# A change to a kernel

A Trainium2 kernel in raw Bass. Each change is traced through the code before it is run; then its result is given, and at the end why.

## The inputs

From the reference program:

~~~python
D_MODEL = 1024
BATCH = 1
SEQ = 256
DEPTH = 2
N_MIXERS = 2
SB_HEADS = 16
SB_HEAD_DIM = D_MODEL // SB_HEADS
SB_BLOCK = 128
RET_HEADS = 4
RET_QK_DIM = D_MODEL // RET_HEADS
RET_V_DIM = 2 * D_MODEL // RET_HEADS
RET_CHUNK = 128
ROPE_BASE = 10000.0
MLP_HIDDEN = 4 * D_MODEL
RMS_EPS = 1e-6
GN_EPS = 1e-6
N_SB_LAYERS = (DEPTH + N_MIXERS - 1) // N_MIXERS
N_RET_LAYERS = DEPTH // N_MIXERS
F32 = jnp.float32
N_A_LAYERS = DEPTH // 2
N_B_LAYERS = DEPTH - N_A_LAYERS
EPS = 1e-6
NEG_INF = -1e30
ROPE_THETA = 10000.0
GLA_HEADS = 4
GLA_DK = D_MODEL // (2 * GLA_HEADS)
GLA_DV = D_MODEL // GLA_HEADS
GLA_GATE_RANK = 16
GLA_TAU = 16.0
GLA_CHUNK = 64
GLA_IN = 2 * GLA_HEADS * GLA_DK + 2 * GLA_HEADS * GLA_DV + GLA_GATE_RANK
NSA_HEADS = 16
NSA_KV_HEADS = 4
NSA_GROUP = NSA_HEADS // NSA_KV_HEADS
NSA_HEAD_DIM = D_MODEL // NSA_HEADS
CMP_BLOCK = 32
CMP_STRIDE = 16
CMP_HIDDEN = 4 * NSA_HEAD_DIM
SEL_BLOCK = 64
SEL_TOPK = 16
WINDOW = 512
NSA_QCHUNK = 32
FFN_DIM = 2816
def setup_inputs(seed=0):
    out = dict(first_inputs(seed))
    for name, value in second_inputs(seed + 1).items():
        if name != "x":
            out[name + "_2"] = value
    return out
def setup_inputs(seed=0):
    import zlib
    import numpy as np
    out = dict(_drawn_inputs(seed))
    spreads = {}
    factors = {'norm_ffn_2': 3.129,
     'gla_norm_2': 4.837,
     'kv_norm_2': 8.0,
     'cmp_pe_k_2': 64.0,
     'cmp_pe_v_2': 64.0,
     'ffn_conv_b_2': 3.095,
     'norm_final_2': 8.678}
    for name, (base, spread) in spreads.items():
        noise = np.random.default_rng([zlib.crc32(name.encode()), seed]).standard_normal(out[name].shape)
        drawn = base * np.exp(spread * noise) if base else spread * noise
        out[name] = __import__('jax').numpy.asarray(drawn.astype(out[name].dtype))
    for name, factor in factors.items():
        out[name] = (out[name] * factor).astype(out[name].dtype)
    return out
~~~

## The kernel

This version passes the check below. Parts that the changes do not touch are left out, as marked.

~~~python
import numpy as np
import concourse.bass as bass
from concourse import mybir
F32 = mybir.dt.float32
F32R = mybir.dt.float32r
I32 = mybir.dt.int32
ALU = mybir.AluOpType
ACT = mybir.ActivationFunctionType
AX = mybir.AxisListType
T = 256
D = 1024
P = 128
TT = T // P
KT = D // P
PIECE = 2048
HALF = PIECE // 2
RAW = 4
RING = 4
# ... lines 19 to 48 left out
G_SB = 0
G_MLP = (16, 80)
G_RET = 48
G_GLA = 112
G_FFN = (128, 179)
G_NSA = 161
G_END = 212
ARENA = 17408
def build(nc, ws, small, narrow, tables, decay, rows, x_in, out):
    from contextlib import ExitStack
    ctx = ExitStack()
    with ctx:
        def sb(name, shape, dt=F32):
            return ctx.enter_context(nc.sbuf_tensor(name, shape, dt))
        def sem(name):
            return ctx.enter_context(nc.semaphore(name))
        ring = sb("ring", [P, RAW, HALF])
        w_hi, w_lo = sb("w_hi", [P, RING, PIECE], F32R), sb("w_lo", [P, RING, PIECE], F32R)
        h = sb("h", [P, TT, D])
        x_hi, x_lo = sb("x_hi", [P, KT, T], F32R), sb("x_lo", [P, KT, T], F32R)
# ... lines 69 to 77 left out
        ps = ctx.enter_context(nc.psum_tensor("ps", [P, 8, 512], F32))
# ... lines 79 to 149 left out
        ns_kc = region(16128, NSA_KV, 2 * CMP)
        ns_hv = region(16256, 2, 2, P)
        ns_gate = region(16768, TT, 48)
        ns_m, ns_l, ns_f = (region(16960 + 16 * j, 4, 2, 2) for j in range(3))
        ns_cm, ns_cl = region(16896, TT, 16), region(16928, TT, 16)
        ns_xhf, ns_xlf = (x[:, :, :].rearrange("p a t -> p (a t)") for x in (x_hi, x_lo))
        ns_xh, ns_xl = (x[:, 0:1920].rearrange("p (i l n) -> p i l n", i=2, n=60) for x in (ns_xhf, ns_xlf))
        ns_cmp_at = ps[:, 4:6, 384:512]
        ns_o = ps[:, 6:8, 384:512]
# ... lines 159 to 165 stand in the diff
        done = sem("piece_done")
        n_ready = sem("narrow_split")
        ss_ready, ms_ready, rstd_ready = sem("sumsq_ready"), sem("meansq_ready"), sem("rstd_ready")
        xs_ready, xt_done = [sem(f"xs_ready{c}") for c in range(2)], sem("norm_transposed")
        fold_ready, out_gained = sem("rstd_folded"), sem("output_gained")
        scale_done, scale_ready = sem("token_scale_spread"), sem("token_scale_ready")
        gains_ready, ones_ready = sem("gains_ready"), sem("ones_ready")
        xT_hi, xT_lo = sem("xT_hi"), sem("xT_lo")
        h_ready = sem("h_ready")
# ... lines 175 to 186 left out
        class Hidden:
# ... lines 188 to 194 left out
            def tiles(self, c):
                n = 2 * self.dn
                return [n * (c % self.slots) + i for i in range(n)]
# ... lines 198 to 258 left out
        nsa_blocks_hi = sem("nsa_blocks_hi")
# ... lines 260 to 266 left out
        nsa_blocks = sem("nsa_blocks")
# ... lines 268 to 299 left out
        def _(sp):
            def x_half(t, c):
                v = slice(c * 512, (c + 1) * 512)
                sp.dma_start(h[:, t, v], x_in[t * P:(t + 1) * P, v]).then_inc(x_loaded[t][c], 16)
            def stream(q, turn=None):
                if turn is not None or q >= RAW:
                    sp.wait_ge(lo_ready, plus(q - RAW + 1, turn, RAW))
# ... lines 307 to 309 left out
                sp.dma_start(ring[:, q % RAW, :], src).then_inc(weights_in[q % RAW], 16)
# ... lines 311 to 324 left out
            for t in range(TT):
                for c in range(2):
                    v = slice(c * 512, (c + 1) * 512)
# ... lines 328 to 331 left out
        def _(pool):
# ... lines 333 to 350 left out
            for u in range(8):
# ... lines 352 to 355 left out
                gp.tensor_tensor(v[:, 0, :], a[:, 0:T], b[:, T:2 * T], ALU.subtract)
# ... lines 357 to 366 left out
            def gla_keys_(p, l):
# ... lines 368 to 374 left out
                b = slice(0, 1) if l == 7 else slice(None)
# ... lines 376 to 412 left out
            def ns_cos(u):
                pool.wait_ge(nsa_q_in, u + 1)
                v = slice(2 * u, 2 * u + 2)
# ... lines 416 to 429 left out
        def _(pe):
# ... lines 431 to 434 left out
            def turn_over(n, t, base=4, part=range(KT)):
                for k in part:
# ... lines 437 to 459 left out
            def split(g, e):
                pe.wait_ge(lo_ready, 2 * g + e + 1)
            def mm3(o, lh, ll, rh, rl, start, stop):
                mm(o, lh, rh, start=start, stop=False, skip_group_check=True)
                mm(o, lh, rl, start=False, stop=False, skip_group_check=True)
                return mm(o, ll, rh, start=False, stop=stop, skip_group_check=True)
            def transposed(g, b, first=None, mid=None, src=(x_hi, x_lo)):
                s = g % RING
                for j in range(2):
                    if j == 1 and mid is not None:
                        mid()
                    for k in range(KT):
                        if j == 0 and k % 4 == 0:
                            split(g, k // 4)
# ... lines 474 to 476 left out
                        r = mm3(ps[:, b, j * T:(j + 1) * T], w_hi[:, s, c:c + P], w_lo[:, s, c:c + P],
                                src[0][:, k, :], src[1][:, k, :], k == 0, k == KT - 1)
                r.then_inc(done, 1)
            def first_unit(g, b, n):
                s = g % RING
                for e in range(2):
                    for j in range(2):
                        if j == 0:
                            split(g, e)
                        for k in (lower, upper)[e]:
# ... lines 487 to 489 left out
                            r = mm3(ps[:, b, j * T:(j + 1) * T], w_hi[:, s, c:c + P], w_lo[:, s, c:c + P],
                                    x_hi[:, k, :], x_lo[:, k, :], (j, k) == (0, 0), k == KT - 1)
                        if (e, j) == (0, 0):
                            turn_over(n, 1, part=upper)
                r.then_inc(done, 1)
            def natural(g, banks, waits=(None, None), first=None, then=None):
                for e in range(2):
                    s = (g + e) % RING
                    for t in range(TT):
                        if e == 0 and waits[t] is not None:
                            pe.wait_ge(*waits[t])
                        for k in range(4):
                            if t == 0 and k % 2 == 0:
                                split(g + e, k // 2)
# ... lines 504 to 506 left out
                            r = mm3(ps[:, banks[t], :], x_hi[:, x, t * P:(t + 1) * P], x_lo[:, x, t * P:(t + 1) * P],
                                    w_hi[:, s, k * 512:(k + 1) * 512], w_lo[:, s, k * 512:(k + 1) * 512],
                                    x == 0, x == KT - 1)
                            if first is not None and (e, t, k) == (0, 0, 2):
                                turn_over(first, 1, part=upper)
                        if t == 1:
                            r.then_inc(done, 1)
                        if then is not None and (e, t) in then:
                            then[e, t]()
            def add(g, tiles, t, k, first, last, src=(y_hi, y_lo)):
                for j in (2 * t, 2 * t + 1):
                    s, c = g % RING, k * D + (j % 2) * 512
                    r = mm3(ps[:, j, :], src[0][:, tiles[k], t * P:(t + 1) * P], src[1][:, tiles[k], t * P:(t + 1) * P],
                            w_hi[:, s, c:c + 512], w_lo[:, s, c:c + 512], first and k == 0, last and k == 1)
                return r
            def accumulate(g, tiles, first, mid=None, src=(y_hi, y_lo), order=(0, 1), wait=None):
                for k in range(2):
                    if k == 1 and mid is not None:
                        mid()
                    split(g, k)
                    for t in order:
                        if wait is not None and (k, t) == (0, 0):
                            pe.wait_ge(*wait)
                        r = add(g, tiles, t, k, first, False, src)
                r.then_inc(done, 1)
            def close(pieces, n, waits={}, src=(y_hi, y_lo)):
                for i, (g, tiles) in enumerate(pieces):
                    for k in range(2):
                        split(g, k)
                        if (i, k) in waits:
                            pe.wait_ge(*waits[i, k])
                        r = add(g, tiles, 0, k, False, i == len(pieces) - 1, src)
                r.then_inc(quarter_done, 1)
                for c in range(2):
                    for i, (g, tiles) in enumerate(pieces):
                        end = i == len(pieces) - 1
                        for k in range(2):
                            at = k * D + c * 512
                            s = g % RING
                            r = mm3(ps[:, 2 + c, :], src[0][:, tiles[k], P:T], src[1][:, tiles[k], P:T],
                                    w_hi[:, s, at:at + 512], w_lo[:, s, at:at + 512], False, end and k == 1)
                            if c == 0 and end and k == 1:
                                r.then_inc(quarter_done, 1)
                            if c == 1 and k == 1:
                                r.then_inc(done, 1)
                            if n is None:
                                continue
                            if len(pieces) == 1:
                                if c == 0 and k == 1:
                                    turn_over(n, 0)
                                if c == 1 and k == 0:
                                    turn_over(n, 1, part=lower)
                            elif i == 0 and k == 1:
                                if c == 0:
                                    turn_over(n, 0)
                                else:
                                    turn_over(n, 1, part=lower)
            def hidden(n, st, freed, ready, following, at=0):
# ... lines 565 to 573 left out
                def down(c):
# ... lines 575 to 579 left out
                    pieces = [(st.down(c_) + i, st.tiles(c_)[2 * i:2 * i + 2])
# ... lines 581 to 584 left out
                    else:
                        for i, (g, tiles) in enumerate(pieces):
                            accumulate(g, tiles, c == 0 and i == 0)
# ... lines 588 to 592 left out
                                                src[:, t, (2 * g + k) * P:(2 * g + k + 1) * P], ident)
                return r
            pe.wait_ge(ones_ready, 1)
            for _ in range(10):
                mm(ps[:, 3, 0:P], ones[:, :], ones[:, :], start=True, stop=True, skip_group_check=True)
            pe.wait_ge(loaded, 16)
            turn_over(0, 0, part=lower)
            for _ in range(12):
                mm(ps[:, 3, 0:P], ones[:, :], ones[:, :], start=True, stop=True, skip_group_check=True)
# ... lines 602 to 614 stand in the diff
                quarter(0, 1)
                turn_over(0, 0, part=upper)
                quarter(1, 0)
                quarter(1, 1).then_inc(done, 1)
                turn_over(0, 1, part=upper)
                split(g + 1, 0)
                quarter(0, 2)
                quarter(1, 2)
                split(g + 1, 1)
                quarter(0, 3)
                quarter(1, 3).then_inc(done, 1)
            def sb_z_(p):
# ... lines 627 to 629 left out
                at = [(4 + 2 * (p % 2) + i, slice(64 * i, 64 * i + 64)) for i in range(2)]
# ... lines 631 to 655 left out
            sb_first(G_SB, (0, 1))
            transposed(G_SB + 2, 2)
            transposed(G_SB + 3, 3, mid=lambda: spread(0, 4))
            pe.wait_ge(sb_v_in, 1)
            transposed(G_SB + 4, 0, mid=lambda: sb_z_(0))
            pe.wait_ge(sb_v_in, 2)
            transposed(G_SB + 5, 1)
            sb_next(0)
            transposed(G_SB + 6, 2, mid=lambda: sb_av(0))
            sb_next(1)
            transposed(G_SB + 7, 3, mid=lambda: sb_av(1))
# ... lines 667 to 669 left out
            natural(G_SB + 8, (0, 1), ((sb_qk, 3), (sb_qk, 4)),
# ... lines 671 to 673 left out
            transposed(G_SB + 10, 2, mid=lambda: sb_av(4))
            sb_next(5)
            pe.wait_ge(sb_out_copied, 5)
            transposed(G_SB + 11, 4, mid=lambda: sb_av(5))
            pe.wait_ge(sb_qk, 7)
            pe.wait_ge(sb_v_in, 4)
            accumulate(G_SB + 12, (0, 1), True, mid=lambda: sb_z_(6))
            sb_z_(7)
            accumulate(G_SB + 13, (2, 3), False)
            sb_turn(6)
            for t in range(TT):
                for k in range(2):
                    if t == 0:
                        split(G_SB + 14, k)
                    pe.wait_ge(sb_out_copied, 6)
                    r = add(G_SB + 14, (4, 5), t, k, False, False)
# ... lines 690 to 692 left out
            r.then_inc(done, 1)
            sb_av(7)
            close([(G_SB + 15, (6, 7))], 1, {(0, 0): (sb_out_copied, 7), (0, 1): (sb_out_copied, 8)})
# ... lines 696 to 859 left out
                b, src = (4 + i, ns_k[:, i, :, :]) if i < 2 else (i % 2, ns_q[:, 2 * (i - 2):2 * (i - 2) + 2, :])
                mm(ps[:, b, :], swap, src, start=True, stop=True).then_inc(nsa_swapped, 1)
            def ns_first(i, e, mid=None):
                g = G_NSA + 7 + 2 * i + e
                s = g % RING
                pe.wait_ge(nsa_blocks, i + 1)
                for l in range(8):
                    if l == 4 and mid is not None:
                        mid()
# ... lines 869 to 875 stand in the diff
                for i in range(2):
                    pe.wait_ge(nsa_inner_hidden, i + 1)
                    for c in range(2):
                        r = nc.tensor.transpose(ps[:, 2 + i, 256 + c * 64:256 + c * 64 + 60],
                                                ns_pre[0:60, i, c * P:(c + 1) * P], ident[0:60, 0:60])
                    r.then_inc(nsa_hidden, 1)
            def ns_cmp_kv():
                pe.wait_ge(nsa_gelu, 3)
                for c in range(2):
# ... lines 885 to 909 left out
            def ns_qk(it):
# ... lines 911 to 921 left out
                for t in range(TT):
                    for i in range(2):
                        v = slice(64 * i, 64 * i + 64)
# ... lines 925 to 957 left out
            def ns_fill(halves=2):
                for _ in range(halves):
# ... lines 960 to 964 left out
                    if n % 4 == 0:
                        pe.wait_ge(nsa_oT_lo, n // 4 + 1)
                        split(G_NSA + 14 + i, k)
                    g, c, v = G_NSA + 14 + i, k * D + (j % 2) * 512, slice(t * P, (t + 1) * P)
                    r = mm3(ps[:, j, :], x_hi[:, 2 * i + k, v], x_lo[:, 2 * i + k, v],
                            w_hi[:, g % RING, c:c + 512], w_lo[:, g % RING, c:c + 512], i + k == 0, False)
                    if n % 8 == 7:
                        r.then_inc(done, 1)
# ... lines 973 to 1030 left out
        def _(act):
# ... lines 1032 to 1043 left out
            def hi_half(q):
                c = (q % 2) * HALF
                act.wait_ge(weights_in[q % RAW], 16 * (q // RAW + 1))
                A(w_hi[:, q // 2 % RING, c:c + HALF], ring[:, q % RAW, :], ACT.Copy).then_inc(hi_ready, 1)
            def hi(g):
                hi_half(2 * g)
                hi_half(2 * g + 1)
            def refill(g):
                if g + RING < G_END:
                    act.wait_ge(done, g + 1)
                    hi(g + RING)
# ... lines 1055 to 1057 left out
            def tiles(n, t, dst=x_hi, base=4, part=range(4)):
                for b in part:
                    act.wait_ge(xt_done, turned_at(n, t, b))
                    if n == "7b":
                        act.wait_ge(xT_lo, xt_at("7b", 0, b) if t else xt_at(7, 1, b))
                    for k in (2 * b, 2 * b + 1):
                        r = A(dst[:, k, t * P:(t + 1) * P], ps[:, base + b, t * T + (k % 2) * P:t * T + (k % 2 + 1) * P],
                              ACT.Copy, scale=gain(n, k))
                    r.then_inc(xT_hi, 1)
            def norm(n, *late, inside=None):
                tiles(n, 0)
                tiles(n, 1, part=(0, 1))
                if inside is not None:
                    inside()
                tiles(n, 1, part=(2, 3))
# ... lines 1073 to 1076 left out
            def spread(n, dst):
                act.wait_ge(scale_done, SCALE_OF[n] + 1)
                A(dst, ps[:, 2, 0:T], ACT.Copy).then_inc(scale_ready, 1)
            def evac(b, g, dst, freed, func=ACT.Copy, scale=1.0):
                act.wait_ge(done, g + 1)
                A(dst, ps[:, b, :], func, scale=scale).then_inc(freed, 1)
            def mlp(n):
                freed, ready, hh, sq = mlp_s[n]
                st = mlp_h[n]
                def up(c):
                    if (n, c) == (0, 4):
                        act.wait_ge(narrow_in, 16)
                        act.wait_ge(rest_loaded, 16)
                        A(n_both[:, :], narrow_raw, ACT.Copy).then_inc(n_ready, 1)
                    for u in (2 * c, 2 * c + 1):
                        g = st.up(c) + u % 2
                        act.wait_ge(done, g + 1)
# ... lines 1094 to 1097 left out
                        i = st.tiles(c)[2 * (u % 2)]
# ... lines 1099 to 1106 left out
            def ffn(n):
# ... lines 1108 to 1114 left out
                def product_hi(u):
                    act.wait_ge(pr, at + u + 1)
                    A(y_hi[:, st.tiles(u // 2)[u % 2], :], prod[:, u % 2, :], ACT.Copy).then_inc(hh, 1)
# ... lines 1118 to 1126 left out
                        refill(st.up(c) + u % 2)
                        act.wait_ge(conv_done, at + u + 1)
                        A(silu[:, u % 2, :], conv[:, u % 2, 0, :], ACT.Silu).then_inc(sl, 1)
                    if u == units - 1:
                        product_hi(u)
                def down(c):
                    if c < st.chunks - st.closing:
                        refill(st.down(c))
                st.run(up, down)
# ... lines 1136 to 1143 stand in the diff
            hi_half(2)
            tiles(0, 1, part=(2, 3))
            hi_half(3)
            for t in range(TT):
                for c in range(2):
                    act.wait_ge(x_loaded[t][c], 16)
            hi(2)
            sumsq(0)
            act.dma_start(tab[:, 0:384], tables[0][:, 0:384]).then_inc(tab_in, 16)
            hi(3)
            refill(G_SB)
            act.wait_ge(rstd_ready, 2)
            for t in range(TT):
# ... lines 1157 to 1164 stand in the diff
                act.wait_ge(sb_z, p + 1)
                A(sb_keep[p % 2], pair_banks(p), ACT.Sigmoid, scale=-1.0).then_inc(sb_kept, 1)
                A(sb_sig[p % 2], pair_banks(p), ACT.Sigmoid).then_inc(sb_taken, 1)
            def sb_copy(p):
                act.wait_ge(sb_turned, p + 1)
                A(sb_at[p % 2], pair_banks(p), ACT.Copy).then_inc(sb_turned_in, 1)
            def sb_hi(p):
                act.wait_ge(sb_out, p + 1)
# ... lines 1173 to 1178 stand in the diff
                if p + 1 < 6:
                    sb_sigmoids(p + 1)
                sb_copy(p)
                sb_hi(p)
                refill(G_SB + 6 + p)
                if p == 3:
                    for t in range(TT):
                        evac(t, G_SB + 9, sb_v[:, t, 512:1024], sb_v_in, scale=rstd[:, t:t + 1])
            sb_sigmoids(6)
            sb_sigmoids(7)
            refill(G_SB + 12)
            refill(G_SB + 13)
# ... lines 1191 to 1193 left out
            refill(G_SB + 14)
# ... lines 1195 to 1199 left out
            norm(1, G_SB + 15)
# ... lines 1201 to 1209 left out
            def ret_scale(hd):
                act.wait_ge(ret_rstd, hd + 1)
                for t in range(TT):
                    v = rt_g[:, t, hd * 512:(hd + 1) * 512]
                    A(v, v, ACT.Copy, scale=rs8[:, 2 * hd + t:2 * hd + t + 1]).then_inc(ret_y, 1)
            def ret_turned(hd):
                for j in range(2):
                    g = 2 * hd + j
                    act.wait_ge(ret_transposed, g + 1)
                    if g >= 4:
                        act.wait_ge(done, G_RET + 24 + g - 4 + 1)
                    i = 2 * g % 8
                    A(y_hi[:, i:i + 2, :], ps[:, rt_t[hd][j], :].rearrange("p (a t) -> p a t", t=T), ACT.Copy)\
                        .then_inc(ret_yT_hi, 1)
            for c in range(1, 8):
# ... lines 1225 to 1227 left out
                for t in range(TT):
                    evac(4 + (2 * c - 2 + t) % 4, G_RET + 9 + 2 * c,
                         (rt_v if c < 4 else rt_g)[:, t, (c % 4) * 512:(c % 4 + 1) * 512], ret_vg,
                         func=ACT.Copy if c < 4 else ACT.Silu, scale=rstd[:, t:t + 1])
# ... lines 1232 to 1247 left out
            def gla_narrow():
                act.wait_ge(narrow_in, 32)
                act.wait_ge(done, G_MLP[1] + 32)
                A(gl_w, gl_w32, ACT.Copy)
                A(gl_alpha, sm[:, S_ALPHA:S_ALPHA + 512], ACT.Copy).then_inc(n_ready, 1)
            norm(5, G_MLP[1] + 30, G_MLP[1] + 31, inside=gla_narrow)
            sumsq(5)
            act.dma_start(rowg[:, :], rows[1:2, :].partition_broadcast(P)).then_inc(row_in, 16)
            refill(G_GLA)
# ... lines 1257 to 1266 stand in the diff
            act.wait_ge(gla_exp, 1)
            A(gl_l[:, :, :], gl_l[:, :, :], ACT.Ln, bias=1.0).then_inc(gla_log, 1)
            refill(G_GLA + 3)
            act.wait_ge(gla_softplus, 1)
            A(gl_x[:, :, :], gl_x[:, :, :], ACT.Exp, scale=-1.0 / 16.0).then_inc(gla_decay, 1)
            def gla_squares(p):
                act.wait_ge(gla_o, p + 1)
                if p:
                    act.wait_ge(gla_sumsq, 4)
# ... lines 1276 to 1281 left out
            def gla_across_(p):
                act.wait_ge(gla_level[p], 9)
                A(gl_across[:, 2 * p:2 * p + 2, :], ps[:, gl_bank[p][0], 0:T].rearrange("p (a t) -> p a t", t=P),
                  ACT.Copy).then_inc(gla_across_in, 1)
            def gla_turned(p):
                for g in (2 * p, 2 * p + 1):
                    act.wait_ge(gla_transposed, g + 1)
                    A(y_hi[:, 2 * g:2 * g + 2, :], ps[:, (2, 3, 5, 6)[g], :].rearrange("p (a t) -> p a t", t=T), ACT.Copy)\
# ... lines 1290 to 1322 left out
            tiles("7b", 0, y_hi)
            spread(7, scale)
            tiles("7b", 1, y_hi)
            refill(G_NSA + 1)
            def ns_raw_(u):
                act.wait_ge(nsa_kv, u + 1)
                for o in range(2):
                    src = ns_kvs[64 * o:64 * o + 64, u, :, :]
                    A(ns_raw[0:64, u, o:o + 3:2, :], src, ACT.Copy)
                    r = A(ns_raw[64:128, u, o:o + 3:2, 0:T - 1], src[:, :, 1:T], ACT.Copy)
                r.then_inc(nsa_raw_in, 1)
            def ns_inner_(i):
                act.wait_ge(done, G_NSA + 9 + 2 * i)
                A(ns_pre[0:60, i, :], ps[0:60, 2 + i, 0:256], ACT.Copy).then_inc(nsa_inner_hidden, 1)
# ... lines 1337 to 1345 left out
            def ns_cmp_keys():
                act.wait_ge(nsa_cmp_kv, 2)
                for o in range(2):
                    r = A(ns_kc[64 * o:64 * o + 64, :, CMP * o:CMP * o + CMP],
                          ps[64 * o:64 * o + 64, 2, 384:448].rearrange("p (a n) -> p a n", n=CMP), ACT.Copy, scale=0.5)
# ... lines 1351 to 1355 left out
            def ns_cmp_copy(c):
                act.wait_ge(nsa_cmp_pT, c + 1)
                A(ns_cp[:, 2 * c:2 * c + 2, :], ns_cmp_at, ACT.Copy).then_inc(nsa_cmp_pT_copied, 1)
# ... lines 1359 to 1366 left out
            def ns_copy(it):
                act.wait_ge(nsa_pT, it + 1)
                if it >= 4:
                    act.wait_ge(nsa_o, it // 2 - 1)
                A(ns_p[it % 4][:, 0, :], ps[:, 6, 0:384], ACT.Copy).then_inc(nsa_pT_copied, 1)
            def ns_hi(pr):
                act.wait_ge(nsa_o, pr + 1)
                A(x_hi[:, pr, :].rearrange("p (t n) -> p t n", n=P), ns_o, ACT.Copy).then_inc(nsa_oT_hi, 1)
            def ns_kd_other(br):
                act.wait_ge(nsa_kd, br + 1)
                for o in range(2):
                    r = A(ns_kd[64 - 64 * o:128 - 64 * o, br, o:o + 3:2, :], ns_kd[64 * o:64 * o + 64, br, o:o + 3:2, :],
                          ACT.Copy)
# ... lines 1380 to 1386 left out
            for i in range(2):
                act.wait_ge(nsa_blocks_f32, i + 1)
                A(ns_xh[:, i, :, :], ns_x[:, i, :, :], ACT.Copy).then_inc(nsa_blocks_hi, 1)
# ... lines 1390 to 1401 left out
            ns_copy(0)
# ... lines 1403 to 1405 left out
            ns_copy(1)
            ns_inner_(1)
            act.wait_ge(done, G_NSA + 10)
            hi_half(2 * (G_NSA + 13))
            ns_exp(3)
            hi_half(2 * (G_NSA + 13) + 1)
            ns_gelu_square()
            ns_copy(2)
            ns_gelu_tanh()
            refill(G_NSA + 10)
            ns_copy(3)
# ... lines 1417 to 1427 left out
            for pr in range(2, 8):
                it = 2 * pr
                ns_copy(it)
                if pr < 7:
                    ns_exp(it + 3)
                ns_copy(it + 1)
# ... lines 1434 to 1438 left out
                if pr in (2, 4):
                    act.wait_ge(done, G_NSA + 13 + pr // 2)
                if pr < 6:
                    hi_half(2 * (G_NSA + 17) + pr - 2)
# ... lines 1443 to 1446 left out
            def out_square(t, c):
                act.wait_ge(h_ready, H_AT[9] - 3 + 2 * t + c)
                v = slice(c * 512, (c + 1) * 512)
                A(out_junk[:, t, v], h[:, t, v], ACT.Square, accum_out=ss8[:, 2 * t + c:2 * t + c + 1]).then_inc(ss_ready, 1)
            def out_scale(t):
# ... lines 1452 to 1454 left out
                A(v, v, ACT.Copy, scale=rstd[:, t:t + 1]).then_inc(xs_ready[0], 1)
# ... lines 1456 to 1462 left out
        def _(dve):
# ... lines 1464 to 1472 left out
            def lo_half(q):
                g, v = q // 2, slice((q % 2) * HALF, (q % 2 + 1) * HALF)
                dve.wait_ge(hi_ready, q + 1)
                V.tensor_tensor(w_lo[:, g % RING, v], ring[:, q % RAW, :], w_hi[:, g % RING, v].bitcast(F32),
                                ALU.subtract).then_inc(lo_ready, 1)
            def lo(g):
                lo_half(2 * g)
                lo_half(2 * g + 1)
            def refill(g):
                if g + RING < G_END:
                    lo(g + RING)
# ... lines 1484 to 1486 left out
            def tiles(n, t, dst=(x_hi, x_lo), base=4, part=range(4)):
                for b in part:
                    dve.wait_ge(xT_hi, xt_at(n, t, b))
                    for k in (2 * b, 2 * b + 1):
                        v = slice(t * P, (t + 1) * P)
                        r = V.scalar_tensor_tensor(dst[1][:, k, v],
                                                   ps[:, base + b, t * T + (k % 2) * P:t * T + (k % 2 + 1) * P],
                                                   gain(n, k), dst[0][:, k, v].bitcast(F32), ALU.mult, ALU.subtract)
                    r.then_inc(xT_lo, 1)
# ... lines 1496 to 1515 left out
            def y_pair(i, b, ready):
                V.tensor_tensor(y_lo[:, i:i + 2, :], ps[:, b, :].rearrange("p (a t) -> p a t", t=T),
                                y_hi[:, i:i + 2, :].bitcast(F32), ALU.subtract).then_inc(ready, 1)
# ... lines 1519 to 1527 left out
            def residual_part(n, g, t, c):
                if t == 0 or c == 0:
                    dve.wait_ge(quarter_done, 2 * residuals[0] - 1 + t)
                else:
                    dve.wait_ge(done, g + 1)
# ... lines 1533 to 1538 left out
            def residual(n, g, following, early=False, inside=None, between=None):
# ... lines 1540 to 1544 left out
                tiles(following, 0)
# ... lines 1546 to 1549 left out
                tiles(following, 1, part=(0, 1))
# ... lines 1551 to 1553 left out
                tiles(following, 1, part=(2, 3))
            def mlp(n):
                freed, ready, hh, sq = mlp_s[n]
                st = mlp_h[n]
                def up(c):
                    if (n, c) == (0, 4):
# ... lines 1560 to 1562 left out
                        V.tensor_tensor(w, raw, w.bitcast(F32), ALU.subtract).then_inc(n_ready, 1)
                    for u in (2 * c, 2 * c + 1):
# ... lines 1565 to 1569 left out
                        i = st.tiles(c)[2 * (u % 2)]
                        V.tensor_tensor(y_lo[:, i:i + 2, :], square[:, u % 2, :].rearrange("p (a t) -> p a t", t=T),
                                        y_hi[:, i:i + 2, :].bitcast(F32), ALU.subtract).then_inc(ready, 1)
# ... lines 1573 to 1578 left out
            def ffn(n):
# ... lines 1580 to 1594 left out
                def product_lo(u):
                    dve.wait_ge(pr, at + u + 1)
                    dve.wait_ge(hh, at + u + 1)
                    i = st.tiles(u // 2)[u % 2]
                    V.tensor_tensor(y_lo[:, i, :], prod[:, u % 2, :], y_hi[:, i, :].bitcast(F32), ALU.subtract)\
                     .then_inc(ready, 1)
                def up(c):
                    for u in (2 * c, 2 * c + 1):
                        g = st.up(c) + u % 2
                        dve.wait_ge(done, g + 1)
# ... lines 1605 to 1629 left out
                st.run(up, down)
                g = behind.pop() + RING
                if g >= G_END:
                    return None
                lo_half(2 * g)
                return lambda: lo_half(2 * g + 1)
            dve.wait_ge(loaded, 16)
            v = sm[:, S_GAIN + GAIN_OF[5] * KT:S_GAIN + (GAIN_OF[5] + 1) * KT]
            V.tensor_tensor(v, v, sm[:, S_GAIN + (GAINS - 1) * KT:S_GAIN + GAINS * KT], ALU.mult).then_inc(gains_ready, 1)
# ... lines 1639 to 1646 stand in the diff
            lo_half(2)
            tiles(0, 1, part=(2, 3))
            lo_half(3)
            lo(2)
            fold(0)
            lo(3)
            def sb_unit(j):
                g, b = ((2, 2), (3, 3), (4, 0), (5, 1), (6, 2), (7, 3), (10, 2), (11, 4))[j]
                dve.wait_ge(done, G_SB + g + 1)
# ... lines 1656 to 1671 left out
            def out_copy(p):
                dve.wait_ge(sb_out_hi, p + 1)
                V.tensor_tensor(y_lo[:, p, :].rearrange("p (t q) -> p t q", q=P),
                                ps[:, 4 + 2 * (p % 2):6 + 2 * (p % 2), 384:512],
                                y_hi[:, p, :].bitcast(F32).rearrange("p (t q) -> p t q", q=P),
                                ALU.subtract).then_inc(sb_out_copied, 1)
            refill(G_SB)
            dve.wait_ge(scale_ready, SCALE_OF[0] + 1)
            sb_unit(0)
# ... lines 1681 to 1689 stand in the diff
            for p in range(6):
                if p + 1 < 6:
                    sb_weigh(p + 1)
                out_copy(p)
                refill(G_SB + 5 + p)
                if p != 2 and p != 3:
                    sb_unit(4 + (p if p < 2 else p - 2))
            sb_weigh(6)
            refill(G_SB + 11)
            sb_weigh(7)
            refill(G_SB + 12)
            refill(G_SB + 13)
            out_copy(6)
            out_copy(7)
            residual(1, G_SB + 15, 1, early=True)
            norm(1, G_SB + 14, G_SB + 15)
# ... lines 1706 to 1716 left out
            for u in range(8):
                dve.wait_ge(done, G_RET + 2 + u + 1)
# ... lines 1719 to 1725 left out
            def ret_norm(hd):
                dve.wait_ge(ret_vg, 10 + 2 * hd)
                for i in (2 * hd, 2 * hd + 1):
# ... lines 1729 to 1733 left out
                    V.scalar_tensor_tensor(v, o, mv[:, i, 0:1], v, ALU.subtract, ALU.mult).then_inc(ret_o_free, 1)
# ... lines 1735 to 1764 left out
            def gla_narrow():
                dve.wait_ge(n_ready, 3)
                w = gl_alpha[96:112, :]
                V.tensor_tensor(w, sm[96:112, S_ALPHA:S_ALPHA + 512], w.bitcast(F32), ALU.subtract)
                raw, w = (v.rearrange("p (k c) -> p k c", c=P)[:, :, 32:48] for v in (gl_w32, gl_w))
                V.tensor_tensor(w, raw, w.bitcast(F32), ALU.subtract).then_inc(n_ready, 1)
            residual(4, G_MLP[1] + 31, 5, inside=gla_narrow)
            refill(G_MLP[1] + 30)
            natural_norm(4, 0, h, h_ready)
            link(V.tensor_copy(rfold, rstd))
# ... lines 1775 to 1781 stand in the diff
            def gla_unit(u):
                dve.wait_ge(done, G_GLA + 2 + u + 1)
                scaled((gl_k if u % 2 else gl_q)[:, 2 * (u // 2):2 * (u // 2) + 2, :], ps[:, 5 + u % 2, :], scale,
                       1.0 if u % 2 else P ** -0.5).then_inc(gla_qk, 1)
            def gla_first(p):
                dve.wait_ge(gla_decay, 1)
                dve.wait_ge(gla_qk, 2 * p + 1)
                v = slice(2 * p, 2 * p + 2)
                V.tensor_tensor(gl_f[:, v, :], gl_q[:, v, :], gl_x[:, v, :], ALU.mult).then_inc(gla_queries[p], 1)
            def gla_queries_(p, l):
# ... lines 1792 to 1796 left out
                b = slice(1, 2) if l == 7 else slice(None)
# ... lines 1798 to 1819 left out
            def gla_step(p, l):
                if l:
                    gla_queries_(p, l)
                gla_copy(p, l)
# ... lines 1824 to 1832 left out
                        hd, c = 2 * p + i, 4 * p + 2 * t + i
                        v = gl_r[:, t, hd * 256:(hd + 1) * 256]
                        r = V.scalar_tensor_tensor(v, ps[:, gl_o[p][t], i * T:(i + 1) * T], rs8[:, c:c + 1], v,
                                                   ALU.mult, ALU.mult)
                r.then_inc(gla_y, 1)
            def gla_turned(p):
                for g in (2 * p, 2 * p + 1):
                    dve.wait_ge(gla_yT_hi, g + 1)
                    y_pair(2 * g, (2, 3, 5, 6)[g], gla_yT_lo)
# ... lines 1842 to 1847 stand in the diff
                dve.wait_ge(gla_small_proj, 2 + i)
                for j in range(2):
                    c = 2 * i + j
                    r = V.tensor_scalar(gl_x[:, c, :], ps[:, (7, 4)[i], j * T:(j + 1) * T],
                                        sm[:, S_BALPHA + c:S_BALPHA + c + 1], -1.0, ALU.add, ALU.mult)
                r.then_inc(gla_alpha, 1)
            dve.wait_ge(gla_alpha, 2)
            V.tensor_scalar(gl_l[:, :, :], gl_x[:, :, :], SOFT_CAP, None, ALU.min).then_inc(gla_logit, 1)
            gla_unit(1)
            dve.wait_ge(gla_log, 1)
            V.tensor_tensor(gl_x[:, :, :], gl_x[:, :, :], gl_l[:, :, :], ALU.max).then_inc(gla_softplus, 1)
            refill(G_GLA + 3)
            gla_unit(2)
            gla_first(0)
            refill(G_GLA + 4)
            dve.wait_ge(tab_in, 64)
# ... lines 1864 to 1872 stand in the diff
                gla_step(1, l - 2)
                if l % 2 == 1:
                    refill(G_GLA + 6 + (l - 3) // 2)
            gla_meansq_(0)
            gla_y_(0)
            gla_meansq_(1)
            refill(G_GLA + 10)
            gla_turned(0)
            refill(G_GLA + 11)
# ... lines 1882 to 1891 left out
            tiles("7b", 0, (y_hi, y_lo))
            tiles("7b", 1, (y_hi, y_lo))
# ... lines 1894 to 1896 left out
            def ns_unit(u):
                dve.wait_ge(done, G_NSA + 2 + u + 1)
                scaled(ns_kvs[:, u, :, :] if u < 2 else ns_k[:, u - 2, :, :], ps[:, ns_bank[u], :], scale).then_inc(nsa_kv, 1)
            def ns_queries(u):
                dve.wait_ge(done, G_NSA + (7 if u == 0 else 11 + u))
                scaled(ns_q[:, 2 * u:2 * u + 2, :], ps[:, u % 2, :], scale, 0.125).then_inc(nsa_q_in, 1)
# ... lines 1903 to 1948 left out
            def ns_cmp(c):
                v = slice(8 * c, 8 * c + 8)
                return ns_cs[:, :, v, :], ns_cm[:, :, v], ns_cl[:, :, v]
            def ns_cmp_scores(c):
# ... lines 1953 to 1959 left out
                V.tensor_tensor(s, s, m.unsqueeze(3).broadcast_to([P, TT, 8, CMP]), ALU.subtract).then_inc(nsa_cmp_shifted, 1)
# ... lines 1961 to 1969 left out
            def ns_scores(it):
                dve.wait_ge(nsa_scores, it + 1)
                if ns_before[it] is not None:
                    dve.wait_ge(nsa_pT, ns_before[it] + 1)
                if it >= 4:
                    dve.wait_ge(nsa_exp, it - 3)
                for i in range(2):
                    for t in range(TT):
                        v = slice(P * t, P * t + P * (t + 1))
                        r = V.tensor_tensor_reduce(ns_s[it][:, i, v], ps[:, 4 + i, v],
                                                   tab[:, C_CAUSAL + v.start:C_CAUSAL + v.stop], -1.0, 3.0e38,
                                                   ALU.add, ALU.min, ns_m[:, it % 4, i, t:t + 1])
                r.then_inc(nsa_max, 1)
# ... lines 1983 to 1993 left out
            def ns_lo(pr):
                dve.wait_ge(nsa_oT_hi, pr + 1)
                V.tensor_tensor(x_lo[:, pr, :].rearrange("p (t n) -> p t n", n=P), ns_o,
                                x_hi[:, pr, :].bitcast(F32).rearrange("p (t n) -> p t n", n=P), ALU.subtract)\
                 .then_inc(nsa_oT_lo, 1)
            def ns_copy(it):
                dve.wait_ge(nsa_pT, it + 1)
                if it >= 4:
                    dve.wait_ge(nsa_o, it // 2 - 1)
                V.tensor_copy(ns_p[it % 4][:, 1, :], ps[:, 7, 0:384]).then_inc(nsa_pT_copied2, 1)
            ns_unit(0)
            refill(G_NSA + 2)
            ns_unit(1)
            refill(G_NSA + 3)
            ns_unit(2)
# ... lines 2009 to 2015 stand in the diff
            def ns_keys(br):
                dve.wait_ge(nsa_sin, br + 1)
                dve.wait_ge(nsa_cos_product, br + 1)
                for o in range(2):
# ... lines 2020 to 2036 stand in the diff
            refill(G_NSA + 7)
            ns_coef(1)
            ns_copy(0)
            ns_scores(2)
            refill(G_NSA + 8)
            ns_coef(2)
            link(V.memset(ns_h[:, 2:4, :, :], 0.0))
            ns_copy(1)
# ... lines 2045 to 2065 stand in the diff
            lo_half(2 * (G_NSA + 16))
            ns_queries(3)
            ns_lo(0)
            ns_sin(5)
            ns_cmp_scores(1)
            ns_lo(1)
            ns_scores(6)
            ns_cmp_p(1)
            ns_scores(7)
            lo_half(2 * (G_NSA + 16) + 1)
            for pr in range(2, 8):
                for it in (2 * pr, 2 * pr + 1):
                    ns_copy(it)
                    if it + 4 < 16:
                        ns_scores(it + 4)
# ... lines 2081 to 2085 left out
                if pr < 6:
                    lo_half(2 * (G_NSA + 17) + pr - 2)
# ... lines 2088 to 2091 left out
            def out_gain(t, c):
                v = slice(c * 512, (c + 1) * 512)
# ... lines 2094 to 2163 left out
def kernel(**inputs):
# ... lines 2165 to 2183 left out
    def mlp(n):
        w = a["w_mlp_up"][n]
        hidden(lambda c: [(w, slice(512 * c + 256 * i, 512 * c + 256 * (i + 1))) for i in range(2)],
# ... lines 2187 to 2191 left out
    def mixer(w, n_cols, n_both, out, first=0):
        for j in range(first):
            both(w, 256 * n_cols + 512 * j)
        for j in range(n_cols):
            cols(w, slice(256 * j, 256 * (j + 1)))
# ... lines 2197 to 2202 left out
    for u in range(4):
        if u == 3:
            both(w, 2 * D + 512)
        for c in (0, D):
            cols(w, slice(c + 256 * u, c + 256 * (u + 1)))
# ... lines 2208 to 2214 left out
    for u in range(2):
        for c in (0, 512):
            cols(w, slice(c + 256 * u, c + 256 * (u + 1)))
# ... lines 2218 to 2224 left out
    for j in (0, 1, 2, 4):
        cols(kv, slice(256 * j, 256 * (j + 1)))
    cols(win, slice(0, 256))
# ... lines 2228 to 2230 left out
    for j in range(1, 4):
        cols(win, slice(256 * j, 256 * (j + 1)))
# ... lines 2233 to 2271 left out
~~~

## The check

Each version is built for the chip and then run in the instruction-level simulator with its race detector on. The run must end, and the outputs must be finite and agree with the reference within bounds. A version can fail by a data race, a semaphore race, a deadlock, NaN or inf, wrong values, a read of memory that it has not written, or a refusal by the build. The simulator fills memory that was never written with NaN and refuses most reads of bytes that still belong to an earlier tile. The race detector takes semaphore waits and drains, with what follows from them, as order. Queue order serves between TensorE's matmuls and transposes, except in the row-tile case below; on another engine it does not order a compute instruction's write after an earlier compute instruction's read, whatever the distance. It also counts as data races, when nothing orders them, two engines on one PSUM bank and 32-partition quadrant, reads included; two matmuls from different row tiles of one tiling mode into one bank and quadrant; and two Pool instructions in which different Q7 cores both read or both write the same 16 partitions, the cores being counted from each operand's start partition. A wait on an engine's compute instruction covers its earlier compute instructions. Most reads of SBUF or PSUM bytes last written under another tensor's name are refused, padding included.

## Change 1, to the kernel above

~~~diff
--- before.py
+++ after.py
@@ -159,7 +159,7 @@
         ns_bank = (3, 0, 4, 5)
         loaded, rest_loaded, narrow_in = sem("small_loaded"), sem("small_rest_loaded"), sem("narrow_loaded")
         x_loaded = [[sem(f"x_loaded{t}{c}") for c in range(2)] for t in range(TT)]
-        quarter_done = sem("quarter_of_stage_done")
+        quarter_done, first_quarter = sem("quarter_of_stage_done"), sem("first_weights_quarter")
         tab_in, row_in = sem("tables_loaded"), sem("row_loaded")
         weights_in = [sem(f"weights_in{s}") for s in range(RAW)]
         hi_ready, lo_ready = sem("piece_hi"), sem("piece_lo")
@@ -602,13 +602,14 @@
             def sb_first(g, banks):
                 def quarter(t, q):
                     for x in (2 * q, 2 * q + 1):
+                        if (t, q) == (0, 0):
+                            pe.wait_ge(*((first_quarter, 2) if x == 0 else (lo_ready, 1)))
                         s, k = (g + q // 2) % RING, x % 4
                         x_tiles(0, x, t)
                         r = mm3(ps[:, banks[t], :], x_hi[:, x, t * P:(t + 1) * P], x_lo[:, x, t * P:(t + 1) * P],
                                 w_hi[:, s, k * 512:(k + 1) * 512], w_lo[:, s, k * 512:(k + 1) * 512],
                                 x == 0, x == KT - 1)
                     return r
-                split(g, 0)
                 quarter(0, 0)
                 turn_over(0, 1, part=lower)
                 split(g, 1)
@@ -869,7 +870,7 @@
                     if l % 4 == 0:
                         split(g, l // 4)
                     w, x = l * 256, (16 * i + 8 * e + l) * 60
-                    r = mm3(ps[:, 2 + i, 0:256], ns_xhf[:, x:x + P], ns_xlf[:, x:x + P],
+                    r = mm3(ps[0:60, 2 + i, 0:256], ns_xhf[:, x:x + 60], ns_xlf[:, x:x + 60],
                             w_hi[:, s, w:w + 256], w_lo[:, s, w:w + 256], e + l == 0, e * l == 7)
                 r.then_inc(done, 1)
             def ns_hidden_t():
@@ -1136,8 +1137,11 @@
             act.wait_ge(ones_ready, 1)
             A(stat[:, 95:96], ones[:, 0:1], ACT.Copy)
             act.wait_ge(gains_ready, 1)
-            tiles(0, 0, part=(0, 1))
-            hi_half(0)
+            tiles(0, 0, part=(0,))
+            act.wait_ge(weights_in[0], 16)
+            for c, signals in ((0, first_quarter), (512, hi_ready)):
+                A(w_hi[:, 0, c:c + 512], ring[:, 0, c:c + 512], ACT.Copy).then_inc(signals, 1)
+            tiles(0, 0, part=(1,))
             hi_half(1)
             tiles(0, 1, part=(0, 1))
             tiles(0, 0, part=(2, 3))
@@ -1157,8 +1161,10 @@
                 evac(t, G_SB + 1, sb_v[:, t, 0:512], sb_v_in, scale=rstd[:, t:t + 1])
             act.wait_ge(scale_done, 1)
             A(scale, ps[:, 4, 0:T], ACT.Copy).then_inc(scale_ready, 1)
-            for g in range(1, 4):
+            for g in range(1, 3):
                 refill(G_SB + g)
+            act.wait_ge(done, G_SB + 4)
+            hi_half(2 * (G_SB + 7))
             def pair_banks(p):
                 return ps[:, 4 + 2 * (p % 2):6 + 2 * (p % 2), 0:384]
             def sb_sigmoids(p):
@@ -1173,6 +1179,7 @@
                 A(y_hi[:, p, :].rearrange("p (t q) -> p t q", q=P), ps[:, 4 + 2 * (p % 2):6 + 2 * (p % 2), 384:512],
                   ACT.Copy).then_inc(sb_out_hi, 1)
             sb_sigmoids(0)
+            hi_half(2 * (G_SB + 7) + 1)
             refill(G_SB + 4)
             refill(G_SB + 5)
             for p in range(6):
@@ -1257,10 +1264,10 @@
             act.wait_ge(fold_ready, 1)
             for t in range(TT):
                 evac(t, G_GLA + 1, gl_v[:, t, 0:512], gla_vr, scale=rfold[:, t:t + 1])
-            refill(G_GLA + 1)
             spread(5, scale)
             act.wait_ge(gla_low_in, 1)
             A(gl_low, gl_low32, ACT.Copy).then_inc(gla_low_in, 1)
+            refill(G_GLA + 1)
             refill(G_GLA + 2)
             act.wait_ge(gla_logit, 1)
             A(gl_l[:, :, :], gl_l[:, :, :], ACT.Exp).then_inc(gla_exp, 1)
@@ -1639,8 +1646,12 @@
             dve.wait_ge(gains_ready, 1)
             for s in range(2):
                 V.memset(sb_a[s][:, :, 383:384], 0.0)
-            tiles(0, 0, part=(0, 1))
-            lo_half(0)
+            tiles(0, 0, part=(0,))
+            for c, waits, signals in ((0, first_quarter, first_quarter), (512, hi_ready, lo_ready)):
+                v = slice(c, c + 512)
+                dve.wait_ge(waits, 1)
+                V.tensor_tensor(w_lo[:, 0, v], ring[:, 0, v], w_hi[:, 0, v].bitcast(F32), ALU.subtract).then_inc(signals, 1)
+            tiles(0, 0, part=(1,))
             lo_half(1)
             tiles(0, 1, part=(0, 1))
             tiles(0, 0, part=(2, 3))
@@ -1681,9 +1692,10 @@
             refill(G_SB + 1)
             sb_unit(1)
             refill(G_SB + 2)
-            refill(G_SB + 3)
+            lo_half(2 * (G_SB + 7))
             dve.wait_ge(tab_in, 16)
             sb_weigh(0)
+            lo_half(2 * (G_SB + 7) + 1)
             sb_unit(2)
             refill(G_SB + 4)
             sb_unit(3)
@@ -1775,7 +1787,6 @@
             refill(G_MLP[1] + 31)
             fold(5)
             refill(G_GLA)
-            refill(G_GLA + 1)
             dve.wait_ge(scale_ready, SCALE_OF[5] + 1)
             dve.wait_ge(gla_small_proj, 1)
             V.tensor_tensor(gl_low32, ps[:, 4, 0:T], scale, ALU.mult).then_inc(gla_low_in, 1)
@@ -1842,6 +1853,7 @@
             dve.wait_ge(gla_low_in, 2)
             v = gl_low[64:80, :]
             V.tensor_tensor(v, gl_low32[64:80, :], v.bitcast(F32), ALU.subtract).then_inc(gla_low_in, 1)
+            refill(G_GLA + 1)
             gla_unit(0)
             refill(G_GLA + 2)
             for i in range(2):
@@ -1864,9 +1876,9 @@
             dve.wait_ge(gla_tree_zero, 1)
             gla_step(0, 0)
             gla_unit(3)
+            gla_step(0, 1)
             gla_first(1)
             refill(G_GLA + 5)
-            gla_step(0, 1)
             for l in range(2, 10):
                 if l < 8:
                     gla_step(0, l)
@@ -2009,7 +2021,7 @@
             refill(G_NSA + 4)
             ns_unit(3)
             refill(G_NSA + 5)
-            for i in range(2):
+            def ns_blocks(i):
                 dve.wait_ge(nsa_blocks_hi, i + 1)
                 V.tensor_tensor(ns_xl[:, i, :, :], ns_x[:, i, :, :], ns_xh[:, i, :, :].bitcast(F32), ALU.subtract)\
                  .then_inc(nsa_blocks, 1)
@@ -2020,17 +2032,19 @@
                     v = slice(64 * o, 64 * o + 64)
                     r = V.tensor_tensor(ns_kd[v, br, o:o + 3:2, :], ns_t1[v, br, :, :], ns_t2[br][v, :, :], ALU.add)
                 r.then_inc(nsa_kd, 1)
+            ns_blocks(0)
+            ns_queries(0)
             ns_sin(0)
+            ns_keys(0)
             ns_sin(1)
-            ns_queries(0)
-            ns_keys(0)
             dve.wait_ge(nsa_small_proj, 1)
             V.tensor_tensor(ns_gt[0:96, :], ps[0:96, 1, 0:T], scale[0:96, :], ALU.mult).then_inc(nsa_gate_scaled, 1)
             dve.wait_ge(nsa_kd, 1)
             ns_rope(0)
             ns_keys(1)
+            ns_blocks(1)
+            ns_scores(0)
             refill(G_NSA + 6)
-            ns_scores(0)
             V.memset(ns_kc[:, :, :], 0.0)
             ns_coef(0)
             ns_scores(1)
@@ -2045,21 +2059,22 @@
             ns_scores(3)
             lo_half(2 * (G_NSA + 13))
             ns_coef(3)
+            ns_copy(2)
             ns_gelu_inner()
-            ns_copy(2)
+            ns_queries(1)
             lo_half(2 * (G_NSA + 13) + 1)
-            ns_queries(1)
             ns_gelu()
             ns_copy(3)
             ns_rope(1)
             refill(G_NSA + 10)
             ns_cmp_values()
             ns_scores(4)
+            lo_half(2 * (G_NSA + 15))
             ns_queries(2)
+            lo_half(2 * (G_NSA + 15) + 1)
             ns_cmp_scores(0)
             ns_coef(4)
             ns_scores(5)
-            refill(G_NSA + 11)
             ns_cmp_p(0)
             ns_rope(2)
             ns_coef(5)
~~~

### Trace

**Step 1. Hunks in order.**
- Sem: new `first_quarter`.
- PE `sb_first`: `split(g, 0)` becomes two waits inside quarter (0,0). It touches `w_hi`/`w_lo` slot 0 columns 0:1024 and bank `banks[0]`.
- PE `ns_first`: M goes from 128 to 60, in banks 2 and 3, columns 0:256.
- ACT prologue: `hi_half(0)` is split into two 512-column copies, between tile parts 0 and 1.
- ACT SB: `refill(G_SB+3)` becomes two halves, the second after `sb_sigmoids(0)`.
- ACT GLA: `refill(G_GLA+1)` comes after the `gl_low` copy.
- DVE prologue and SB: the mirrored splits.
- DVE GLA: `refill(G_GLA+1)` comes after the third `gla_low_in`, and `gla_step(0,1)` before `gla_first(1)`.
- DVE NSA: `ns_blocks(i)` becomes a function with its two calls apart. `ns_queries(0)`, `ns_keys(0)`, `ns_scores(0)`, `ns_copy(2)` and `ns_queries(1)` move. `refill(G_NSA+11)` becomes two earlier halves.

**Step 2. `first_quarter` counts.** ACT copies columns 0:512 and gives +1. DVE waits for 1, writes `w_lo` 0:512 and gives +1, making 2. PE waits for 2. Can DVE meet its wait with its own increment? No: that increment follows the wait. Can PE reach 2 by other increments? There are only two. The second ACT copy gives `hi_ready` 1, DVE waits for 1 and gives `lo_ready` 1. `hi_half(1)` then makes 2, as `lo_half(1)` expects. Both totals match the removed calls.

**Step 3. PE coverage.** For (0,0), x=0 reads columns 0:512 after `first_quarter` 2, and x=1 reads 512:1024 after `lo_ready` 1. `x_tiles(0, x, t)` needs only part 0 for x=0,1. Quarter (1,0) comes after `split(g, 1)`, which is `lo_ready` 2. Ring slot 0 is refilled after `lo_ready` 1. That DVE instruction follows the other DVE reader and, through `hi_ready` 1, both ACT readers. No reader is left uncovered.

**Step 4. Does the old `split(g, 0)` carry another order?** It used to imply that DVE had finished tile parts 0 and 1. Now `lo_ready` 1 precedes part 1. After quarter (0,0), `turn_over(0, 1, part=lower)` writes banks 4 and 5 in the t=1 columns, while ACT and DVE may read bank 5 at t=0. A bank conflict follows unless `turn_over` waits itself, and its body is left out. Printed callers bear on it. Later in `sb_first`, `turn_over(0, 1, part=upper)` writes banks 6 and 7 after quarters with x up to 3 only. No printed wait there covers `tiles(0, 0, part=(2, 3))`. `first_unit` likewise turns the upper t=1 part after touching only `lower`. So the passing code needs a wait for the t=0 readers inside `turn_over`. This is strong inference, though not a printed line.

**Step 5. Prologue deadlock.** ACT part 1 now stands behind `weights_in[0]`, a load that needs nothing from PE (q=0 is below RAW). PE's quarter (0,0) itself waits for part 0 and the two weight pieces only. The chain moves forward.

**Step 6. `ns_first`.** `x:x + 60` has x=0 first. The last of i=0 is 15·60=900, ending at 960. The last of i=1 is 31·60=1860, ending at 1920, exactly the view. The old 128-wide read for i=0 ran to 1028, into i=1's block. With `ns_blocks(1)` now later, that would have been a race or a stale read; the 60-column slice removes it. The writer of i=1 covers 960:1920 and PE waits for `nsa_blocks` 2 before using it. Output rows 0:60 are what `ns_inner_` reads, `ps[0:60, 2 + i, 0:256]`. lhsT is [128,60], rhs [128,256], out [60,256]: legal.

**Step 7. Written bits.** The skill page on PSUM says `first_mm` clears only the written quadrants, so quadrants 2 and 3 of banks 2 and 3 are no longer cleared here. The next shown writer there is `nc.tensor.transpose` to columns 256:316 and 320:380 on 128 partitions, an overwriting use that passes no accumulation. `ns_cmp_kv`'s matmuls on columns 384:448 are left out. A group start there clears its own region, but those flags cannot be read.

**Step 8. SB refill halves.** The removed `refill(3)` waited for `done` 4. Now `act.wait_ge(done, G_SB + 4)` is the same 4, then `hi_half(14)`, sigmoids, `hi_half(15)`. DVE runs `lo_half(14)`, `sb_weigh(0)`, `lo_half(15)`. Does `sb_sigmoids(0)` need piece 7? `sb_z_(0)` is in the middle of `transposed(G_SB + 4)`, before piece 7, and its units 0 and 1 are already copied. Both engines keep the order 14, 15, then piece 8.

**Step 9. GLA.** ACT gives `gla_low_in` 2 before its refill. DVE waits for 2, subtracts to 3, then refills. Piece +5's weights are the only thing delayed; `gla_unit(0)` needs piece +2. Order stays +4, +5, +6. `gla_step(0,1)` needs level-1 results of pair 0, while `gla_first(1)` feeds pair 1 in other rows of `gl_f`. A hang needs PE to place piece +9 or pair 1 ahead of that level. PE's order is left out. `gla_step(1, 0)` still follows `gla_first(1)`.

**Step 10. NSA start.** `ns_queries(0)` waits for `done` G_NSA+7, so piece +6, whose lo came from `refill(G_NSA + 2)`. It used to wait after `ns_sin(1)` and now waits before `ns_sin(0)`. Piece +6 would have to wait for sin or the second blocks to cycle; neither is suggested by bank 0, freed by `nsa_kv` 2. `ns_keys(0)` waits for `nsa_sin` 1 and the first cosine product. `ns_blocks(1)` comes before `ns_scores(0)`, so the `nsa_blocks` count that PE's `ns_first(1, 0)` waits for is not behind scores on DVE. Piece +10's lo now follows `ns_scores(0)`, so PE must issue `ns_qk(0)` before `ns_first(1, 1)` waits on it. ACT's `ns_copy(0)` and `ns_copy(1)` precede `ns_inner_(1)`, agreeing with that order. Whether `ns_x` shares arena bytes with `ns_q` or `ns_kd` is not printed.

**Step 11. NSA middle.** `ns_copy(2)` waits for `nsa_pT` 3. ACT also takes copy 2 before `ns_gelu_tanh`, so pT 3 cannot depend on the tanh. `ns_queries(1)` waits for piece +11, ready through `refill(G_NSA+7)`, and does not need piece +13's second half.

**Step 12. Piece +15.** The lo halves run 26, 27, (28, 29), 30, 31, 32: monotone, none missing. Each waits for `hi_ready`, and ACT's hi must follow `done` of piece +11 because the slot is the same, so w_lo reuse is covered. Could ACT's hi for +15 sit behind `ns_cmp_scores(0)` or `ns_scores(5)`? Those ACT lines are left out, so a cycle is possible but unsupported.

**Step 13. Weighing.** No printed line gives a failure. What remains is hidden: the `turn_over` wait, first if absent, then PE and ACT order in NSA. The riskiest new access is the narrowed `ns_xlf[:, x:x + 60]` beside the delayed second block write, closed by `pe.wait_ge(nsa_blocks, i + 1)` and the end 960. The forecast is a pass.

Verdict before the run: it passes the check (chance of passing: 77 in 100).

### Result

The version passed the check. It also gave the right result on a Trainium2 chip.

## Why change 1 passed

A near version failed with a data race:

~~~text
RaceCondition: Single-core race (core 0)
READ(x_lo) without proper synchronization with prior op WRITE(x_lo) which is DVE instruction #924, but this READ is only synchronized with DVE instructions through #921.
Prior Instruction I-13803 : DVE TensorTensor wait:S[nsa_blocks_hi]>=2 out=[dt.float32r@x_lo_set+960:[[2048, 128], [1, 960]]] in=[dt.float32@arena_set+6336:[[17408, 128], [1, 960]], dt.float32@x_hi_set+960:[[2048, 128], [1, 960]]] op=AluOpType.subtract  update:S[nsa_blocks]++1
[cut]
~~~

From that version to this one:

~~~diff
--- before.py
+++ after.py
@@ -871,5 +871,5 @@
                         split(g, l // 4)
                     w, x = l * 256, (16 * i + 8 * e + l) * 60
-                    r = mm3(ps[:, 2 + i, 0:256], ns_xhf[:, x:x + P], ns_xlf[:, x:x + P],
+                    r = mm3(ps[0:60, 2 + i, 0:256], ns_xhf[:, x:x + 60], ns_xlf[:, x:x + 60],
                             w_hi[:, s, w:w + 256], w_lo[:, s, w:w + 256], e + l == 0, e * l == 7)
                 r.then_inc(done, 1)
~~~

The rule comes from the check, and the message shows what breaking it costs: a matmul may read only bytes whose writes either are covered by the waits that precede it on PE or themselves wait for that matmul to be done. `ns_first(0, e)` waits for `nsa_blocks` 1, given by `ns_blocks(0)`, which covers columns 0:960 of `ns_xlf`. This change moves `ns_blocks(1)`, writer of 960:1920, behind `ns_keys(1)`.

`ns_xlf[:, x:x + 60]` keeps the reads inside: for i=0 the last start is 15·60 = 900, ending at 960. With `x:x + P`, starts 840 and 900 (e=1, l=6 and 7) run to 968 and 1028, into the second block.

The near version kept that width and raced. Its message names the DVE subtract writing `x_lo_set+960` after `S[nsa_blocks_hi]>=2`, DVE #924, while the read is ordered only through #921. It does not name the matmul; likely one of those two.

The earlier kernel had the wide read too, but wrote both blocks back to back, before `ns_sin(0)` and `ns_queries(0)`. A later DVE signal that PE awaited before e=1 likely covered the second; PE's call order is left out.

The surplus columns of the stationary operand fed only output rows 60:128, while `ns_inner_` reads `ps[0:60, 2 + i, 0:256]`. Whether the near version would give right values on a chip is not run.

The trace in hindsight. Step 6 decided it: it found the old read ending at 1028 inside the second block, tied the hazard to the delayed `ns_blocks(1)`, and closed it with the 60-column slice. The near run confirms that. Step 4 inferred a wait inside `turn_over`, whose body is left out. Step 3 took the tile need of `x_tiles` on trust. Steps 7, 9, 10 and 12 left group flags, PE order, arena overlap and ACT order open. The pass shows that none of these makes the checker fail this version; the chip run gave the right result, without proving each order.

To carry over. When a block's write is moved later than its neighbour's, compute the last start plus the full slice width of every read guarded by the earlier count, and check that it ends inside the block that count covers, even where the surplus columns feed only unused output rows.
